# A change to a kernel

A Trainium2 kernel in raw Bass. Each change is traced through the code before it is run; then its result is given, and at the end why.

## The inputs

From the reference program:

~~~python
D_MODEL = 1024
BATCH = 1
SEQ = 512
DEPTH = 2
HEAD_DIM = 64
N_HEADS_A = 8
N_HEADS_B = 8
N_KV_HEADS_B = 2
DILATED_BRANCHES = ((128, 1), (512, 4), (2048, 16))
WINDOW_B = 128
REL_BUCKETS = 32
REL_MAX_DIST = 1024
N_REL_HEADS = N_HEADS_A + N_HEADS_B
D_ATTN_IN = (3 * N_HEADS_A + N_HEADS_B + 2 * N_KV_HEADS_B) * HEAD_DIM
D_ATTN_OUT = (N_HEADS_A + N_HEADS_B) * HEAD_DIM
RWKV_HEAD = 64
RWKV_HEADS = D_MODEL // RWKV_HEAD
DECAY_LORA = 64
AAA_LORA = 64
GATE_LORA = 128
D_FF = 4 * D_MODEL
N_ATTN_LAYERS = (DEPTH + 1) // 2
N_RWKV_LAYERS = DEPTH // 2
NORM_EPS = 1e-6
GN_EPS = 64e-5
NEG_INF = -1e30
F32 = jnp.float32
DEPTH_2 = 1
PLE_DIM = 256
S5_WIDTH = 512
S5_GROUP = 16
S5_GROUPS = S5_WIDTH // S5_GROUP
S5_STATE = 64
S5_DT_MIN = 1e-3
S5_DT_MAX = 1e-1
LRU_WIDTH = 1280
LRU_HEADS = 10
LRU_HEAD_DIM = LRU_WIDTH // LRU_HEADS
LRU_C = 8.0
CONV_WIDTH = 4
IN_COLS = 2 * S5_WIDTH + 2 * LRU_WIDTH + 2 * D_MODEL
_drawn_inputs = setup_inputs
def setup_inputs(seed=0):
    out = dict(first_inputs(seed))
    for name, value in second_inputs(seed + 1).items():
        if name != "x":
            out[name + "_2"] = value
    return out
def setup_inputs(seed=0):
    import zlib
    import numpy as np
    out = dict(_drawn_inputs(seed))
    spreads = {}
    factors = {'attn_sink': 8.0,
     'rk_gn_b': 4.613,
     'rk_w1': 5.709,
     'rk_w2': 6.013,
     's5_a_re_2': 64.0,
     's5_a_im_2': 37.576,
     's5_log_dt_2': 45.056,
     's5_b_re_2': 52.864,
     's5_b_im_2': 54.632,
     's5_c_re_2': 52.768,
     's5_c_im_2': 51.952,
     'conv_b_2': 5.697,
     'lru_b_a_2': 44.761,
     'lru_b_x_2': 8.0,
     'g_post_2': 2.849}
    for name, (base, spread) in spreads.items():
        noise = np.random.default_rng([zlib.crc32(name.encode()), seed]).standard_normal(out[name].shape)
        drawn = base * np.exp(spread * noise) if base else spread * noise
        out[name] = __import__('jax').numpy.asarray(drawn.astype(out[name].dtype))
    for name, factor in factors.items():
        out[name] = (out[name] * factor).astype(out[name].dtype)
    return out
~~~

## The kernel

This version passes the check below. Parts that the changes do not touch are left out, as marked.

~~~python
from contextlib import ExitStack
import numpy as np
import concourse.bass as bass
from concourse import mybir
P = 128
SEQ = 512
D = 1024
DT = D // P
FF = 4 * D
FT = FF // P
HEAD = 64
NORM_EPS = 1e-6
GN_EPS = 64e-5
NEG = -1e30
ARENA = 30800
UPB = 8
RING = 4
AHEAD = 2
BLOCK = UPB * P
CH = 64
# ... lines 21 to 24 left out
XT = S5W // P
# ... lines 26 to 35 left out
SINK_W = 3 * P + SEQ
# ... lines 37 to 44 left out
DENSE = [
    ("qk", 13, DT), ("v", 5, DT), ("attn_out", DT, DT),
    ("up0a", FT // 2, DT), ("down0a", DT, FT // 2), ("up0b", FT // 2, DT), ("down0b", DT, FT // 2),
    ("r", DT, DT), ("lora_w", 1, DT), ("k", DT, DT), ("lora_a", 1, DT), ("lora_g", 2, DT), ("rv", DT, DT), ("o", DT, DT),
    ("up1a", FT // 2, DT), ("down1a", DT, FT // 2), ("up1b", FT // 2, DT), ("down1b", DT, FT // 2),
    ("w_in", 2 * XT + 2 * LT + 2 * DT, DT), ("lru", 2 * LT, 1), ("glu", 2 * XT, XT), ("w_bs", DT, XT), ("w_bl", DT, LT), ("w_out", DT, DT), ("ple", DT, PLE // P), ("gate", DT, DT),
# ... lines 51 to 57 stand in the diff
    for name, n, k in DENSE:
        first_block[name], first_tile[name] = len(last_tile), tile
        units = n * k
        for b in range(-(-units // UPB)):
            last = min(units, (b + 1) * UPB) - 1
# ... lines 63 to 69 left out
FIRST_BLOCK, FIRST_TILE, LAST_TILE, SPLIT_COUNT, LEAD_COUNT = plan()
SHAPE = {name: (n, k) for name, n, k in DENSE}
NBLOCKS = len(LAST_TILE)
IN_TILES = ([("s5x", x) for x in range(XT)] + [("lrux", x) for x in range(LT)] + [("gs", x) for x in range(DT)]
# ... lines 74 to 79 stand in the diff
WIDE = 3
# ... lines 81 to 96 stand in the diff
_at = 0
for _name, _n in [("norm_g", 8 * DT), ("mu_prev", 6 * DT), ("mu_next", 6 * DT), ("k_k", DT), ("k_a", DT),
                  ("r_k", DT), ("gn_w", DT), ("gn_b", DT), ("w0", 2 * DT), ("a0", 2 * DT), ("g_pre", DT),
                  ("g_post", DT), ("a_re", ST), ("a_im", ST), ("log_dt", ST), ("s5_d", XT),
# ... lines 101 to 113 left out
def constants():
# ... lines 115 to 123 left out
    row, col = np.arange(CH)[:, None], np.arange(CH)[None, :]
# ... lines 125 to 152 left out
def program(nc, t, out):
    ctx = ExitStack()
    with ctx:
# ... lines 156 to 158 left out
        def sem(name):
            if name not in sems:
                sems[name] = ctx.enter_context(nc.semaphore(name))
            return sems[name]
        def rounded(name, buf, width, first=0, dtype=F32R):
            return nc.alloc_sbuf_tensor_at(name, [P, width], dtype, offset=nc.lookup_mloc(buf).addr + 4 * first)
# ... lines 165 to 172 left out
        sq = sb("sq", 2 * SEQ)
        spare = sb("spare", SEQ)
        small = sb("small", 64)
        der = sb("der", 6 * DT + DT + 8 * ST + 2 * LT)
        s5c = sb("s5c", ST * 2 * 32)
        arena = sb("arena", ARENA)
        ps = ctx.enter_context(nc.psum_tensor("ps", [P, 8 * SEQ], F32))
        lines_dram = nc.dram_tensor("bias_lines", [16, 2 * SEQ], F32)
        tables_dram = nc.dram_tensor("s5_tables", [ST, P, 2 * SEQ], F32)
        top = [0]
        def take(width):
            a = arena[:, top[0]:top[0] + width]
            top[0] += width
            assert top[0] <= ARENA, top[0]
            return a
        def take_rounded(name, width):
            take(width)
            return rounded(name, arena, width, top[0] - width)
# ... lines 191 to 193 left out
        def bank(b, width=SEQ):
            return ps[:, b * SEQ:b * SEQ + width]
        def out_bank(name, j):
            return bank(j if LEAD <= j < LED.get(name, 0) else (FIRST_TILE[name] + j) % 2)
        def tile(buf, i):
            return buf[:, bass.ts(i, SEQ)]
        def u_tile(i, shift=0):
            return u[:, bass.ds(i * PAD + 1 + shift, SEQ)]
        def u_lo_tile(i):
            return u_lo[:, bass.ds(i * PAD + 1, SEQ)]
        def col(name, i=0):
            return cols[:, bass.ds(COLS[name] + i, 1)]
        def const(name, i=0, width=P):
            return consts[:, CONSTS[name] + i * width:CONSTS[name] + (i + 1) * width]
        def square_tile(n, x):
# ... lines 209 to 215 stand in the diff
            return a.rearrange("p (c s) -> p c s", c=NCH)
        def columns_of_level(a, l, h):
            return a.rearrange("p (b h w) -> p b h w", h=2, w=1 << l)[:, :, h, :]
# ... lines 219 to 227 left out
        def derived(at, n=1):
            return der[:, at:at + n]
        wbuf = take(DT * SEQ)
# ... lines 231 to 235 left out
        bias = [take(SINK_W) for _ in range(4)]
# ... lines 237 to 243 left out
        attnT_lo = rounded("attnT_lo", arena, DT * SEQ, bias0 - DT * SEQ)
        attnT_hi = rounded("attnT_hi", arena, DT * SEQ, top[0] - DT * SEQ)
        s5_in = arena[:, bias0:bias0 + ST * 64]
        s5_t = [arena[:, bias0 + ST * (64 + 32 * n):bias0 + ST * (96 + 32 * n)] for n in range(2)]
# ... lines 248 to 254 stand in the diff
        top[0] = stage0
        rT = wbuf
        y_lo = rounded("y_lo", arena, DT * SEQ)
        k_mix_hi = rounded("k_mix_hi", arena, DT * SEQ, top[0])
# ... lines 259 to 270 left out
        mixes = [mix_r, kTr, mix_k, mix_r, vTr, mix_k]
        mix_parts = {0: (r_mix_hi, r_mix_lo), 2: (k_mix_hi, k_mix_lo)}
        top[0] = pair0
# ... lines 274 to 300 left out
        top[0] = stage0
        in_u_hi = rounded("in_u_hi", arena, DT * SEQ)
# ... lines 303 to 350 left out
        y_ready, y_taken = sem("y_ready"), sem("y_taken")
# ... lines 352 to 354 left out
        def _(sp):
# ... lines 356 to 399 left out
            def load_bias(i, half):
                for e in range(2):
                    head = i * 2 + e if half == 0 else i + 8 + 4 * e
                    src = bass.AP(lines_dram, head * (2 * SEQ), [[1, P], [1, SINK_W]])
# ... lines 404 to 429 left out
            sp.wait_ge(sem("sq_used"), means_before(9))
# ... lines 431 to 448 left out
        def _(pe):
# ... lines 450 to 509 left out
            def mean_square(n, x):
                pe.wait_ge(sem("sq_ready"), DT * n + x + 1)
# ... lines 512 to 526 stand in the diff
                def all_but_last(j):
                    if j == DT - 1:
                        pe.wait_ge(sem("sq_summed"), sums_before(n + 1))
# ... lines 530 to 535 stand in the diff
                        pe.wait_ge(sem("sq_summed"), sums_before(n + 1))
                        pe.wait_ge(sem("rms_ready"), n)
                        mean_columns(square_tile(n, 0), True, True)
# ... lines 539 to 541 left out
            def split_tile(n):
                def ready(x):
                    pe.wait_ge(sem("u_split"), DT * n + x + 1)
# ... lines 545 to 610 left out
            pe.wait_ge(y_taken, FIRST_TILE["attn_out"])
# ... lines 612 to 621 left out
            dense("attn_out", lambda x: (tile(attnT_hi, x), tile(attnT_lo, x)),
                  rhs_ready=lambda j, x: pe.wait_ge(sem("attn_split"), 2 * (x % 4) + x // 4 + 1) if j == 0 else None,
                  midway=summed_squares(1))
            mean_square(1, DT - 1)
            spread_root(1)
            def mlp(n, first_norm):
                def up(part, **kw):
                    dense(f"up{n}{part}", lambda x: (tile(mlp_u_hi, x), u_lo_tile(x)), **kw)
                def down(half, **kw):
                    dense(f"down{n}{'ab'[half]}", lambda x: (tile(mid_hi, x), tile(mid_lo, x)), rhs_ready=lambda j, x: (
                        pe.wait_ge(sem("mid_split"), FT * n + FT // 2 * half + x + 1) if j == 0 else None), **kw)
# ... lines 633 to 645 stand in the diff
                    pe.wait_ge(sem("kk_clamped"), x - 1)
                nc.tensor.matmul(bank(4 + x % 2), const("head_sum"), sq[:, x % 2 * SEQ:(x % 2 + 1) * SEQ],
                                 start=True, stop=True).then_inc(sem("kk_summed"), 1)
# ... lines 649 to 661 left out
            first, last = (lambda per, c=0: c), (lambda per, c=0: (DT - 1) * per + c)
# ... lines 663 to 669 left out
            for m, (name, _) in enumerate(MIXES):
                def mix_ready(x):
                    pe.wait_ge(sem("mixed"), DT * m + x + 1)
# ... lines 673 to 678 left out
                    pe.wait_ge(sem("mix_split"), DT * (m // 2) + x + 1)
# ... lines 680 to 701 left out
            def each_scored(d, F):
                for c in range(NCH):
                    for e in range(2):
                        rows, crossed, at = slice(e * HEAD, (e + 1) * HEAD), slice((1 - e) * HEAD, (2 - e) * HEAD), slice(c * CH, (c + 1) * CH)
# ... lines 706 to 710 left out
            def each_turned_al(d, F, v=None):
                for c in range(NCH):
                    for e in range(2):
                        rows, crossed, at = slice(e * HEAD, (e + 1) * HEAD), slice((1 - e) * HEAD, (2 - e) * HEAD), slice(c * CH, (c + 1) * CH)
# ... lines 715 to 720 left out
            def last_half(d, l):
                for c in range(NCH):
                    for e in range(2):
                        rows, crossed, at = slice(e * HEAD, (e + 1) * HEAD), slice((1 - e) * HEAD, (2 - e) * HEAD), slice(c * CH, (c + 1) * CH)
                        mm = nc.tensor.matmul(columns_of_level(B[d][rows, at], l, 1 - d), R[d]["TT"][rows, at],
                                              columns_of_level(R[d]["X"][rows, at], l, 1 - d), start=True, stop=True)
# ... lines 727 to 752 left out
            def pair(parity, n, prev, nxt):
# ... lines 754 to 796 left out
                            each_half(B[d], R[d]["TT"], R[d]["X"], l, 1 - d).then_inc(sem("dt_ready"), 1)
# ... lines 798 to 846 left out
                        mm = nc.tensor.matmul(O[d][rows, at], R[d]["S"][rows, at], F[d]["ro"][rows, at],
                                              start=False, stop=True, skip_group_check=True)
                    return mm
                def read_by_outputs(d):
                    for j in range(1, NCH):
                        _, at = of_step(j, d)
                        for e in range(2):
                            rows, crossed = slice(e * HEAD, (e + 1) * HEAD), slice((1 - e) * HEAD, (2 - e) * HEAD)
# ... lines 855 to 857 left out
                def step_matrices(d):
                    for j in range(1, NCH - 1):
                        _, at = of_step(j, d)
                        for e in range(2):
                            rows, crossed = slice(e * HEAD, (e + 1) * HEAD), slice((1 - e) * HEAD, (2 - e) * HEAD)
# ... lines 863 to 865 left out
                for d in range(2):
                    pe.wait_ge(sem("t_updated"), n(10, 2 * (LEVELS - 2) + d + 1))
                    pe.wait_ge(sem("inner_taken"), n(6, 3 + d))
                    for j in range(NCH):
                        c, at = of_step(j, d)
                        for e in range(2):
                            crossed = slice((1 - e) * HEAD, (2 - e) * HEAD)
# ... lines 873 to 915 left out
            out_variances(last)
            def last_outputs(x):
                pe.wait_ge(sem("y_split"), x + 1)
            dense("o", lambda x: (tile(y_hi, x), tile(y_lo, x)), lead=last_outputs, midway=summed_squares(5))
# ... lines 920 to 928 stand in the diff
                else:
                    pe.wait_ge(sem("s5_in_taken"), 4 * p)
                pe.wait_ge(y_taken, FIRST_TILE["w_in"] + max(p // 2 + 1, LED["w_in"]))
# ... lines 932 to 957 left out
            dense("w_in", lambda x: (tile(in_u_hi, x), u_lo_tile(x)), lead=split_tile(3), after=s5_slot)
# ... lines 959 to 970 left out
            dense("w_bs", lambda x: tile(s5g, x),
                  rhs_ready=lambda j, x: pe.wait_ge(y_taken, FIRST_TILE["glu"] + 2 * x + 2) if j == 0 else None)
            dense("w_bl", lambda x: tile(lrug, x),
                  rhs_ready=lambda j, x: pe.wait_ge(sem("lru_gated"), x + 1) if j == 0 else None)
            dense("w_out", lambda x: (tile(in_u_hi, x), tile(gs_lo, x)),
                  rhs_ready=lambda j, x: pe.wait_ge(sem("merged_split"), x + 1) if j == 0 else None, midway=summed_squares(9))
# ... lines 977 to 986 left out
        def _(act):
            def squares(n, x, src):
                if n % 2 == 0 and n not in FOLDED and x >= 2:
                    act.wait_ge(sem("sq_used"), means_before(n) + x - 1)
                nc.scalar.activation(square_tile(n, x), src, ACT.Square).then_inc(sem("sq_ready"), 1)
            def split_high(b, i=0, step=0):
                slot = slice(b % RING * BLOCK, (b % RING + 1) * BLOCK)
                act.wait_ge(landed[b % RING], i * (16 * step // RING) + 16 * (b // RING + 1))
# ... lines 995 to 1009 stand in the diff
                        act.wait_ge(sem("x_loaded"), 16)
                    else:
                        act.wait_ge(sem("h_ready"), (n // 2 - 1) * DT + x + 1)
                    if n in FOLDED:
                        g = col("norm_g", n * DT + x)
                        nc.scalar.activation(tile(mlp_u_hi, x), tile(h, x), ACT.Copy, scale=g).then_inc(sem("u_high"), 1)
                    squares(n, x, tile(h, x))
                if n not in FOLDED:
                    root_mean(n)
            def take_out(name, n, dst=wbuf, splits=0, splits_next=False):
                for x in range(DT):
# ... lines 1021 to 1024 left out
                    act.wait_ge(y_ready, FIRST_TILE[name] + x + 1)
                    squares(n, x, bank((FIRST_TILE[name] + x) % 2))
                    nc.scalar.activation(tile(dst, x), bank((FIRST_TILE[name] + x) % 2), ACT.Copy).then_inc(y_taken, 1)
# ... lines 1028 to 1030 left out
            def take_tile(name, x, dst, func=ACT.Copy, **kw):
                act.wait_ge(y_ready, FIRST_TILE[name] + x + 1)
                nc.scalar.activation(dst, out_bank(name, x), func, **kw).then_inc(y_taken, 1)
# ... lines 1034 to 1053 left out
            for x in range(DT):
# ... lines 1055 to 1060 left out
                nc.scalar.activation(by_block(tile(qT, x))[:, :, ::-1], by_block(bank((FIRST_TILE["qk"] + x) % 2)), ACT.Copy,
                                     scale=float(HEAD) ** -0.5).then_inc(y_taken, 1)
# ... lines 1063 to 1116 left out
            def mlp(n, first_norm):
# ... lines 1118 to 1130 left out
                for half, part in enumerate("ab"):
# ... lines 1132 to 1148 left out
                    for x in range(DT):
                        for b in range(b0 + 2 * x + AHEAD, b0 + 2 * x + 2 + AHEAD):
                            split_high(b)
                        if half == 0:
                            act.wait_ge(y_ready, t0 + x + 1)
                            nc.scalar.activation(tile(wbuf, x), bank((t0 + x) % 2), ACT.Copy).then_inc(y_taken, 1)
                            if n == 1:
                                for j in (2 * x, 2 * x + 1):
                                    turn_table(j)
# ... lines 1158 to 1173 stand in the diff
                    act.wait_ge(y_ready, FIRST_TILE["k"] + DT)
                at = MU0 + MIXES[m][1] * DT + x
                nc.scalar.activation(tile(mixes[m], x), u_tile(x), ACT.Copy, scale=der[:, at:at + 1]
                                     ).then_inc(sem("mix_started"), 1)
            def mix_high(m, x):
                act.wait_ge(sem("mixed"), m * DT + x + 1)
                nc.scalar.activation(tile(mix_parts[m][0], x), tile(mixes[m], x), ACT.Copy).then_inc(sem("mix_high"), 1)
# ... lines 1181 to 1191 stand in the diff
                for b in range(b0 + RING + early, b0 + wide + AHEAD):
                    split_high(b)
                for x in range(DT):
                    if wide <= x < DT - AHEAD:
                        split_high(b0 + x + AHEAD)
                    if after is not None and x >= DT - AHEAD:
                        split_high(FIRST_BLOCK[after] + x + AHEAD - DT)
                    take_tile(name, x, tile(dst, x))
                    if beside is not None:
                        beside(x)
            def k_mix_beside(x):
# ... lines 1203 to 1212 left out
            def kk_square(x):
                if x >= 2:
                    act.wait_ge(sem("kk_summed"), x - 1)
                nc.scalar.activation(sq[:, x % 2 * SEQ:(x % 2 + 1) * SEQ], tile(kTr, x), ACT.Square,
                                     scale=col("k_k", x)).then_inc(sem("kk_squared"), 1)
            def kk_root(x):
                act.wait_ge(sem("kk_clamped"), x + 1)
                nc.scalar.activation(tile(kk, x), tile(kk, x), ACT.Sqrt).then_inc(sem("kk_root"), 1)
# ... lines 1221 to 1234 left out
            def decays(n, F, d):
                act.wait_ge(sem("decay_scanned"), n(2, d + 1))
                nc.scalar.activation(F[d]["ka"], F[d]["ro"], ACT.Exp, scale=DECAY).then_inc(sem("decays_ready"), 1)
                act.wait_ge(sem("decays_ready"), n(4, 2 * d + 1))
                nc.scalar.activation(F[d]["ro"], F[d]["ro"], ACT.Exp, scale=-DECAY).then_inc(sem("decays_ready"), 1)
            def take_value(x):
# ... lines 1241 to 1249 stand in the diff
            take_split("k", kTr, None, lora_mixes_beside)
            mix_starts(5)
            take_tile("lora_a", 0, lo_a)
            act.wait_ge(y_taken, FIRST_TILE["lora_g"])
# ... lines 1254 to 1302 left out
            def pair(parity, n, prev, nxt):
# ... lines 1304 to 1344 left out
                for j in range(NCH - 1):
                    for d in range(2):
# ... lines 1347 to 1351 left out
                        nc.scalar.activation(R[d]["S"][:, to * CH:(to + 1) * CH], bank(4 * d + 1)[:, c * CH:(c + 1) * CH], ACT.Identity,
                                             scale=p_end[parity][d][:, c:c + 1]).then_inc(sem("state_ready"), 1)
# ... lines 1354 to 1368 left out
            out_squares(last)
            out_logs(last)
            out_inverses(last)
            y_high(last)
# ... lines 1373 to 1381 stand in the diff
                    for b in range(RING, LED["w_in"] + AHEAD):
                        split_high(FIRST_BLOCK["w_in"] + b)
                if LED["w_in"] <= n < len(IN_TILES) - AHEAD:
                    split_high(FIRST_BLOCK["w_in"] + n + AHEAD)
                act.wait_ge(y_ready, t0 + n + 1)
                src = out_bank("w_in", n)
                if name == "s5x":
                    nc.scalar.activation(tile(s5x, x), src, ACT.Copy).then_inc(y_taken, 1)
                elif name == "lrux":
                    nc.scalar.activation(lrux[:, x * LPAD + CONV - 1:(x + 1) * LPAD], src, ACT.Copy).then_inc(y_taken, 1)
                elif name in ("gs", "gl"):
                    nc.scalar.activation(tile(gs if name == "gs" else gl, x), src, ACT.Sigmoid).then_inc(y_taken, 1)
                else:
# ... lines 1395 to 1399 left out
                    nc.scalar.activation(sgt[k % 2], src, ACT.Sigmoid).then_inc(sem("silu_sigmoid"), 1)
# ... lines 1401 to 1406 left out
            act.wait_ge(sem("gelu_ready"), XT)
            for x in range(LT):
                act.wait_ge(y_ready, t0 + 2 * x + 1)
                nc.scalar.activation(rate[x], bank((t0 + 2 * x) % 2), ACT.Sigmoid, bias=col("b_a", x)).then_inc(y_taken, 1)
# ... lines 1411 to 1453 left out
            for x in range(DT):
                act.wait_ge(sem("h_ready"), 4 * DT + x + 1)
                nc.scalar.activation(tile(in_u_hi, x), tile(h, x), ACT.Copy).then_inc(sem("h_high"), 1)
# ... lines 1457 to 1459 left out
            for x in range(DT):
                act.wait_ge(y_ready, FIRST_TILE["gate"] + x + 1)
                if x >= 2:
                    act.wait_ge(sem("gated"), x - 1)
                nc.scalar.activation(sgt[x % 2], bank((FIRST_TILE["gate"] + x) % 2), ACT.Sigmoid).then_inc(y_taken, 1)
# ... lines 1465 to 1475 left out
        def _(dve):
            V_ = nc.vector
# ... lines 1478 to 1481 left out
            def link(ins):
                mark(ins)
# ... lines 1484 to 1494 stand in the diff
                dve.wait_ge(sem("rstd_ready"), n + 1)
                for x in range(DT + 2):
                    if x < DT:
                        scaled(g, x, tile(h, x), u_tile(x))
                    if split is not None and x >= 2:
                        dve.wait_ge(sem("u_high"), split * DT + x - 1)
                        V_.tensor_tensor(u_lo_tile(x - 2), u_tile(x - 2), tile(u_hi, x - 2).bitcast(F32), ALU.subtract
                                         ).then_inc(sem("u_split"), 1)
            def sum_square(n, x):
                dve.wait_ge(sem("sq_ready"), DT * n + x + 1)
                if x >= 2:
                    dve.wait_ge(sem("sq_summed"), sums_before(n) + x - 1)
                V_.tensor_tensor(square_tile(n, 0), square_tile(n, 0), square_tile(n, x), ALU.add
                                 ).then_inc(sem("sq_summed"), 1)
# ... lines 1509 to 1514 stand in the diff
                for x in range(DT + 2):
                    if x < DT:
                        scaled(g, x, tile(buf, x), tile(buf, x))
                    if 1 <= x <= DT:
                        dve.wait_ge(sem("normed"), normed_before(n) + x)
                        V_.tensor_tensor(tile(h, x - 1), tile(h, x - 1), tile(buf, x - 1), ALU.add
                                         ).then_inc(sem("h_ready"), 1)
                    if split is not None and x >= 2:
                        dve.wait_ge(sem("u_high"), split * DT + x - 1)
                        V_.scalar_tensor_tensor(out=u_lo_tile(x - 2), in0=tile(h, x - 2),
                                                scalar=col("norm_g", (n + 1) * DT + x - 2),
                                                in1=tile(mlp_u_hi, x - 2).bitcast(F32), op0=ALU.mult, op1=ALU.subtract
                                                ).then_inc(sem("u_split"), 1)
# ... lines 1528 to 1531 left out
            TT, TS, STT = V_.tensor_tensor, V_.tensor_scalar, V_.scalar_tensor_tensor
# ... lines 1533 to 1540 left out
            TS(th, th, PI_BELOW, -PI_BELOW, ALU.min, ALU.max).then_inc(sem("s5_angles"), 1)
# ... lines 1542 to 1625 left out
            def weights(n):
                r, at = n % 4, slice(SINK_AT, SINK_AT + key_width(n))
                dve.wait_ge(sem("p_ready"), n + 1)
                V_.reciprocal(small[:, 16 + r:17 + r], small[:, 8 + r:9 + r]).then_inc(sem("rden_ready"), 1)
                dve.wait_ge(sem("rden_ready"), n + 1)
                TS(p_sb[r][:, at], p_sb[r][:, at], small[:, 16 + r:17 + r], None, ALU.mult).then_inc(sem("p_scaled"), 1)
# ... lines 1632 to 1646 left out
            def phase(j):
# ... lines 1648 to 1650 left out
                iota = const("iota", 0, SEQ)
                link(TS(a, iota, der[:, PHH + j:PHH + j + 1], None, ALU.mult))
                link(TS(b, a, ROUND, -ROUND, ALU.add, ALU.add))
                link(TT(a, a, b, ALU.subtract))
# ... lines 1655 to 1661 stand in the diff
                    dve.wait_ge(sem("relu_ready"), i * 8 + (done + j + 1))
                    TT(mid[:, at], out_bank(f"up{n}{part}", j), relu[j % 2], ALU.mult).then_inc(y_taken, 1)
                def middle(part, j, i=0):
                    t0, done = FIRST_TILE[f"up{n}{part}"], n * FT + "ab".index(part) * FT // 2
                    at = bass.ds(i * (8 * SEQ) + j * SEQ, SEQ)
                    dve.wait_ge(y_taken, i * 8 + (t0 + j + 1))
                    TT(mid[:, at], mid[:, at], bank(6), ALU.mult).then_inc(sem("mid_ready"), 1)
                    dve.wait_ge(sem("mid_high"), i * 8 + (done + j + 1))
                    TT(mid_lo[:, at], mid[:, at], mid_hi[:, at].bitcast(F32), ALU.subtract).then_inc(sem("mid_split"), 1)
                for half, part in enumerate("ab"):
                    if half == 0:
                        for j in range(WIDE):
                            evacuate(part, j)
                        sum_squares(first_norm)
# ... lines 1676 to 1682 stand in the diff
                            if j == 8:
                                dve.wait_ge(sem("rstd_ready"), first_norm + 1)
                            for m in middles_beside(j):
                                middle(part, m)
                    else:
                        with dve.Fori(0, 2) as i:
                            for j in range(8):
                                evacuate(part, j, i)
                                middle(part, j, i)
                    if n == 1 and half == 0:
                        for j in range(ST):
                            phase(j)
# ... lines 1695 to 1727 stand in the diff
                    TS(tile(kk, n), bank(4 + n % 2), 1e-24, None, ALU.max).then_inc(sem("kk_clamped"), 1)
                if 1 <= n <= DT:
                    dve.wait_ge(sem("kk_root"), n)
                    V_.reciprocal(tile(kk, n - 1), tile(kk, n - 1)).then_inc(sem("kk_inverse"), 1)
# ... lines 1732 to 1739 left out
            def decay_sums(n, F, d):
                r = F[d]
                dve.wait_ge(sem("z_taken"), n(6, 1 + d))
                src, dst = (r["ka"], r["ro"]) if d == 0 else (r["ka"][:, ::-1], r["ro"][:, ::-1])
# ... lines 1744 to 1749 left out
            def decayed_kk(n, F, ends_at, d):
                r = F[d]
                to, at, first = [(slice(1, CH), slice(0, CH - 1), 0), (slice(0, CH - 1), slice(1, CH), CH - 1)][d]
                al, by = chunks(r["al"]), chunks(pair_tile(kk, n))
                dve.wait_ge(sem("decays_ready"), n(4, 2 * (d + 1)))
                V_.tensor_copy(ends_at[d], ends(r["ro"], d)).then_inc(sem("p_end_ready"), 1)
# ... lines 1756 to 1818 left out
                            V_.transpose(R[d]["TT"], R[d]["T"]).then_inc(sem("t_turned"), 1)
# ... lines 1820 to 1868 left out
            first, last = (lambda per, c=0: c), (lambda per, c=0: (DT - 1) * per + c)
# ... lines 1870 to 1881 left out
            for d in range(2):
                out_with_bonus(last, final, d)
            for d in range(2):
                out_gated(last, final, d)
            out_summed(last)
# ... lines 1887 to 1894 stand in the diff
                    return lrux[:, x * LPAD + n:x * LPAD + n + SEQ]
                part = conv_sum[x % 2]
                dve.wait_ge(y_taken, t0 + XT + x + 1)
# ... lines 1898 to 1942 left out
            for k in range(XT + LT):
                dst = tile(s5g, k) if k < XT else tile(lrug, k - XT)
# ... lines 1945 to 2034 left out
                G.tensor_copy(chunks(R[d]["TT"]), eye).then_inc(sem("tt_filled"), 1)
# ... lines 2036 to 2089 left out
def lay_out(**inputs):
# ... lines 2091 to 2102 left out
    w_in = units(a["w_in_2"][0])
# ... lines 2104 to 2111 left out
        for part, at in (("a", slice(0, half)), ("b", slice(half, FF))):
# ... lines 2113 to 2161 left out
~~~

## The check

Each version is built for the chip and then run in the instruction-level simulator with its race detector on. The run must end, and the outputs must be finite and agree with the reference within bounds. A version can fail by a data race, a semaphore race, a deadlock, NaN or inf, wrong values, a read of memory that it has not written, or a refusal by the build. The simulator fills memory that was never written with NaN and refuses most reads of bytes that still belong to an earlier tile.

## Change 1, to the kernel above

~~~diff
--- before.py
+++ after.py
@@ -51,7 +51,7 @@
 ]
 SPLIT = {"qk", "v", "attn_out", "r", "k", "o", "w_in", "up0a", "down0a", "up0b", "down0b", "up1a", "down1a", "up1b", "down1b",
          "w_out", "ple", "gate"}
-LED = {"up0a": 3, "r": 3, "k": 3, "up1a": 3, "w_in": 3}
+LED = {"up0a": 3, "r": 6, "k": 3, "up1a": 3, "w_in": 4}
 def plan():
     first_block, first_tile, last_tile, split_count, lead_count = {}, {}, [], [], {}
     tile = split = 0
@@ -74,6 +74,7 @@
             + [("gl", x) for x in range(DT)] + [("s5g", x) for x in range(XT)] + [("lrug", x) for x in range(LT)])
 IN_COLUMN = {"s5x": 0, "s5g": XT, "lrux": 2 * XT, "lrug": 2 * XT + LT, "gs": 2 * XT + 2 * LT, "gl": 2 * XT + 2 * LT + DT}
 FOLDED = (2, 6)
+JOINED = (3, 7)
 MIXES = [("r", 0), ("lora_w", 1), ("k", 2), ("lora_a", 4), ("lora_g", 5), ("rv", 3)]
 NORM_STEPS = 6
 LEAD = 2
@@ -81,16 +82,20 @@
 def normed_before(n):
     return DT * (n - sum(f < n for f in FOLDED))
 def means_before(n):
-    return sum(1 if f in FOLDED else 2 if f % 2 else DT for f in range(n))
+    return sum(1 if f in FOLDED else 6 if f in JOINED else 0 if f - 1 in JOINED else 2 if f % 2 else DT for f in range(n))
+def crossed_sum(x):
+    return 4 * x - 2 if x else 1
+def added_sums(x):
+    return 4 * x + 1
 def summed(n):
-    return DT - 1 if n in FOLDED else DT - 2 if n % 2 else 0
+    return DT - 1 if n in FOLDED else crossed_sum(DT - 1) + 1 if n in JOINED else DT - 2 if n % 2 else 0
 def sums_before(n):
     return sum(summed(f) for f in range(n))
 BLOCKS = SEQ // P
 GATED = 2 * DT + XT + LT
 S5_PAIRS = ST // 2
 def s5_in_after(p):
-    return XT - 1 + 3 * p
+    return max(XT - 1 + 3 * p, LED["w_in"])
 def s5_out_after(p):
     return XT + 4 + 3 * p
 COLS = {}
@@ -209,7 +214,19 @@
             if n in FOLDED:
                 return tile(wbuf, x)
             return u_tile(x) if n % 2 else sq[:, x % 2 * SEQ:(x % 2 + 1) * SEQ]
-        root, root_inverse = small[:, 48:48 + BLOCKS], small[:, 52:52 + BLOCKS]
+        def root(n):
+            at = 32 if n in JOINED else 57 if n - 1 in JOINED else 48
+            return small[:, at:at + BLOCKS]
+        def root_inverse(n):
+            at = 44 if n - 1 in JOINED else 52
+            return small[:, at:at + BLOCKS]
+        joined_square = small[:, 12:12 + BLOCKS]
+        def spread_bank(n):
+            return bank(7 if n - 1 in JOINED else 6)
+        def joined_tile(c, x):
+            return (u_tile(x), sq[:, min(x, 1) * SEQ:(min(x, 1) + 1) * SEQ], tile(by_gain, x))[c]
+        def joined_mean(c):
+            return bank(5)[:, (c - 1) * BLOCKS:c * BLOCKS] if c else bank(7)[:, 0:BLOCKS]
         def of_head(a, e):
             return a[e * HEAD:(e + 1) * HEAD, :]
         def chunks(a):
@@ -248,7 +265,8 @@
         tmp0 = bias0 + ST * 128
         top[0] = stage0
         mid, mid_lo, mid_hi = take_parts("mid", FT // 2 * SEQ)
-        mlp_u_hi = take_rounded("mlp_u_hi", DT * SEQ)
+        by_gain = take(DT * SEQ)
+        mlp_u_hi = rounded("mlp_u_hi", arena, DT * SEQ, top[0] - DT * SEQ)
         relu = [take(SEQ) for _ in range(2)]
         turn_a, turn_b = [take(SEQ) for _ in range(2)], [take(SEQ) for _ in range(2)]
         turn_cs = [take(2 * SEQ) for _ in range(2)]
@@ -512,15 +530,15 @@
                 if x == 0 and n:
                     pe.wait_ge(sem("rms_ready"), n)
                 mean_columns(square_tile(n, x), x == 0, x == DT - 1)
-            def mean_columns(squares, first, last):
+            def mean_columns(squares, first, last, out=bank(7)):
                 for b in range(BLOCKS):
-                    mm = nc.tensor.matmul(bank(7)[:, b:b + 1], squares[:, b * P:(b + 1) * P], const("mean", 0, 1),
+                    mm = nc.tensor.matmul(out[:, b:b + 1], squares[:, b * P:(b + 1) * P], const("mean", 0, 1),
                                           start=first and b == 0, stop=last and b == BLOCKS - 1)
                 mm.then_inc(sem("sq_used"), 1)
             def spread_root(n):
                 pe.wait_ge(sem("root_inverted"), n + 1)
                 for b in range(BLOCKS):
-                    mm = nc.tensor.matmul(bank(6)[:, b * P:(b + 1) * P], root_inverse[:, b:b + 1].to_broadcast([P, P]),
+                    mm = nc.tensor.matmul(spread_bank(n)[:, b * P:(b + 1) * P], root_inverse(n)[:, b:b + 1].to_broadcast([P, P]),
                                           const("ident"), start=True, stop=True)
                 mm.then_inc(sem("rstd_ready"), 1)
             def summed_squares(n):
@@ -530,6 +548,23 @@
                         pe.wait_ge(sem("rms_ready"), n)
                         mean_columns(square_tile(n, 0), True, False)
                 return all_but_last
+            def joined_sums(n):
+                def all_but_last(j):
+                    if j == DT - 1:
+                        pe.wait_ge(sem("sq_summed"), sums_before(n) + added_sums(DT - 2))
+                        pe.wait_ge(sem("rms_ready"), n)
+                        for c in range(3):
+                            mean_columns(joined_tile(c, 0), c < 2, False, joined_mean(c))
+                return all_but_last
+            def joined_roots(n):
+                pe.wait_ge(sem("sq_ready"), DT * n + 2 * DT - 1)
+                mean_columns(joined_tile(0, DT - 1), False, True, joined_mean(0))
+                pe.wait_ge(sem("sq_summed"), sums_before(n) + crossed_sum(DT - 1))
+                mean_columns(joined_tile(1, DT - 1), False, False, joined_mean(1))
+                pe.wait_ge(sem("sq_ready"), DT * n + 2 * DT)
+                mean_columns(joined_tile(2, DT - 1), False, True, joined_mean(2))
+                spread_root(n)
+                spread_root(n + 1)
             def folded_root(n):
                 def between(j):
                     if j == WIDE + 3:
@@ -633,13 +668,9 @@
                 up("a", lead=split_tile(n + 1), midway=folded_root(first_norm))
                 down(0, steps=4)
                 up("b", steps=2)
-                down(1, midway=summed_squares(first_norm + 1))
-                mean_square(first_norm + 1, DT - 1)
-                spread_root(first_norm + 1)
+                down(1, midway=joined_sums(first_norm + 1))
+                joined_roots(first_norm + 1)
             mlp(0, 2)
-            for x in range(DT):
-                mean_square(4, x)
-            spread_root(4)
             def head_norm(x):
                 pe.wait_ge(sem("kk_squared"), x + 1)
                 if x >= 2:
@@ -920,9 +951,6 @@
             mean_square(5, DT - 1)
             spread_root(5)
             mlp(1, 6)
-            for x in range(DT):
-                mean_square(8, x)
-            spread_root(8)
             def s5_in(p):
                 if p == 0:
                     pe.wait_ge(sem("s5b_landed"), 16)
@@ -995,15 +1023,21 @@
                 nc.scalar.activation(ring_hi[:, slot], ring[:, slot], ACT.Copy).then_inc(sem("weights_high"), 1)
             def split_u_high(n, u_hi):
                 for x in range(DT):
-                    act.wait_ge(sem("normed"), normed_before(n) + x + 1)
+                    if n - 1 in JOINED:
+                        act.wait_ge(sem("normed"), normed_before(n - 1) + min(2 * x + 3, 2 * DT))
+                    else:
+                        act.wait_ge(sem("normed"), normed_before(n) + x + 1)
                     nc.scalar.activation(tile(u_hi, x), u_tile(x), ACT.Copy).then_inc(sem("u_high"), 1)
             def load_root():
                 nc.scalar.activation(small[:, 56:57], const("eps", 3, 1), ACT.Sqrt)
             def root_mean(n):
-                act.wait_ge(sem("sq_used"), means_before(n + 1))
+                act.wait_ge(sem("sq_used"), means_before(n) + 4 if n in JOINED else means_before(n + 1))
                 if n:
                     act.wait_ge(sem("root_inverted"), n)
-                nc.scalar.activation(root, bank(7)[:, 0:BLOCKS], ACT.Sqrt, bias=const("eps", 0, 1)).then_inc(sem("rms_ready"), 1)
+                nc.scalar.activation(root(n), bank(7)[:, 0:BLOCKS], ACT.Sqrt, bias=const("eps", 0, 1)).then_inc(sem("rms_ready"), 1)
+            def joined_root(n):
+                act.wait_ge(sem("sq_summed"), sums_before(n))
+                nc.scalar.activation(root(n), joined_square, ACT.Sqrt).then_inc(sem("rms_ready"), 1)
             def pre_norm(n):
                 for x in range(DT):
                     if n == 0:
@@ -1158,16 +1192,19 @@
                         else:
                             act.wait_ge(y_taken, t0 + x + 1)
                             squares(first_norm + 1, x, tile(wbuf, x))
+                            g = col("norm_g", (first_norm + 1) * DT + x)
+                            nc.scalar.activation(joined_tile(2, x), tile(wbuf, x), ACT.Square, scale=g).then_inc(sem("sq_ready"), 1)
                             if x == DT - 2:
                                 load_root()
                 root_mean(first_norm + 1)
+                joined_root(first_norm + 2)
             mlp(0, 2)
             split_high(FIRST_BLOCK["r"] + AHEAD)
-            pre_norm(4)
+            split_high(FIRST_BLOCK["r"] + AHEAD + 1)
             act.wait_ge(sem("mu_ready"), 1)
             def mix_start(m, x):
                 if m == 0:
-                    act.wait_ge(sem("normed"), normed_before(4) + x + 1)
+                    act.wait_ge(sem("normed"), normed_before(3) + 2 * x + 2)
                 if x == 0 and m in (3, 4):
                     act.wait_ge(y_ready, FIRST_TILE["r"] + DT)
                 if x == 0 and m == 5:
@@ -1181,11 +1218,11 @@
             def mix_starts(m):
                 for x in range(DT):
                     mix_start(m, x)
-                    if m == 0 and x >= 2:
-                        mix_high(m, x - 2)
-                if m == 0:
-                    mix_high(m, DT - 2)
-                    mix_high(m, DT - 1)
+                    if m == 0:
+                        mix_high(m, x)
+                        b = RING + x - DT // 2
+                        if RING <= b < LED["r"]:
+                            split_high(FIRST_BLOCK["r"] + b)
             def take_split(name, dst, after, beside=None, early=0):
                 b0 = FIRST_BLOCK[name]
                 wide = LED[name]
@@ -1241,9 +1278,8 @@
                 take_tile("rv", x, tile(vTr, x))
             first, last = (lambda per, c=0: c), (lambda per, c=0: (DT - 1) * per + c)
             mix_starts(0)
-            split_high(FIRST_BLOCK["r"] + AHEAD + 1)
             mix_starts(1)
-            take_split("r", rT, "k", k_mix_beside)
+            take_split("r", rT, "k", k_mix_beside, max(LED["r"] - RING, 0))
             split_high(FIRST_BLOCK["k"] + AHEAD)
             take_tile("lora_w", 0, lo_w, ACT.Tanh)
             split_high(FIRST_BLOCK["k"] + AHEAD + 1)
@@ -1373,9 +1409,8 @@
             take_out("o", 5, kTr, splits=AHEAD)
             mlp(1, 6)
             split_high(FIRST_BLOCK["w_in"] + AHEAD)
-            pre_norm(8)
+            split_high(FIRST_BLOCK["w_in"] + AHEAD + 1)
             split_u_high(8, in_u_hi)
-            split_high(FIRST_BLOCK["w_in"] + AHEAD + 1)
             t0 = FIRST_TILE["w_in"]
             for n, (name, x) in enumerate(IN_TILES):
                 if n == 0:
@@ -1484,11 +1519,11 @@
                 dve.wait_ge(sem("param_step"), steps[0])
             def inverse_root(n):
                 dve.wait_ge(sem("rms_ready"), n + 1)
-                if n:
+                if n and n - 1 not in JOINED:
                     dve.wait_ge(sem("rstd_ready"), n)
-                V_.reciprocal(root_inverse, root).then_inc(sem("root_inverted"), 1)
-            def scaled(g, x, src, dst):
-                V_.scalar_tensor_tensor(out=dst, in0=src, scalar=col(g[0], g[1] + x), in1=bank(6),
+                V_.reciprocal(root_inverse(n), root(n)).then_inc(sem("root_inverted"), 1)
+            def scaled(g, x, src, dst, by=bank(6)):
+                V_.scalar_tensor_tensor(out=dst, in0=src, scalar=col(g[0], g[1] + x), in1=by,
                                         op0=ALU.mult, op1=ALU.mult).then_inc(sem("normed"), 1)
             def pre_norm(n, g, split=None, u_hi=None):
                 inverse_root(n)
@@ -1509,6 +1544,40 @@
             def sum_squares(n):
                 for x in range(1, summed(n) + 1):
                     sum_square(n, x)
+            def crossed(n, x):
+                dve.wait_ge(y_taken, FIRST_TILE["down0b" if n == 3 else "down1b"] + x + 1)
+                if x >= 2:
+                    dve.wait_ge(sem("sq_summed"), sums_before(n) + added_sums(x - 1))
+                V_.scalar_tensor_tensor(out=joined_tile(1, x), in0=tile(wbuf, x), scalar=col("norm_g", n * DT + x), in1=tile(h, x),
+                                        op0=ALU.mult, op1=ALU.mult).then_inc(sem("sq_summed"), 1)
+            def joined_added(n, x):
+                dve.wait_ge(sem("sq_ready"), DT * n + 2 * x + 2)
+                dve.wait_ge(sem("sq_summed"), sums_before(n) + crossed_sum(x))
+                for c in range(3):
+                    V_.tensor_tensor(joined_tile(c, 0), joined_tile(c, 0), joined_tile(c, x), ALU.add
+                                     ).then_inc(sem("sq_summed"), 1)
+            def joined_inverses(n):
+                inverse_root(n)
+                dve.wait_ge(sem("sq_used"), means_before(n + 1))
+                dve.wait_ge(sem("root_inverted"), n + 1)
+                s, by = joined_square, root_inverse(n)
+                link(V_.tensor_tensor(s, joined_mean(2), by, ALU.mult))
+                link(V_.scalar_tensor_tensor(out=s, in0=joined_mean(1), scalar=2.0, in1=s, op0=ALU.mult, op1=ALU.add))
+                link(V_.tensor_tensor(s, s, by, ALU.mult))
+                link(V_.tensor_tensor(s, s, root(n - 1), ALU.add))
+                V_.tensor_scalar(s, s, NORM_EPS, None, ALU.max).then_inc(sem("sq_summed"), 1)
+                inverse_root(n + 1)
+                dve.wait_ge(sem("rstd_ready"), n + 1)
+            def branch_scaled(n, x):
+                scaled(("norm_g", n * DT), x, tile(wbuf, x), tile(wbuf, x))
+            def branch_added(n, x, normed):
+                dve.wait_ge(sem("normed"), normed_before(n) + normed)
+                V_.tensor_tensor(tile(h, x), tile(h, x), tile(wbuf, x), ALU.add).then_inc(sem("h_ready"), 1)
+            def next_scaled(n, g, x):
+                if x == 0:
+                    dve.wait_ge(sem("rstd_ready"), n + 2)
+                dve.wait_ge(sem("h_ready"), n // 2 * DT + x + 1)
+                scaled(g, x, tile(h, x), u_tile(x), spread_bank(n + 1))
             def post_norm(n, g, buf=wbuf, split=None):
                 inverse_root(n)
                 dve.wait_ge(sem("rstd_ready"), n + 1)
@@ -1655,7 +1724,7 @@
                 link(STT(out=a, in0=iota, scalar=der[:, PHL + j:PHL + j + 1], in1=a, op0=ALU.mult, op1=ALU.add))
                 link(TS(b, a, ROUND, -ROUND, ALU.add, ALU.add))
                 TT(a, a, b, ALU.subtract).then_inc(sem("s5_phase"), 1)
-            def mlp(n, first_norm, g):
+            def mlp(n, first_norm):
                 def evacuate(part, j, i=0):
                     t0, done = FIRST_TILE[f"up{n}{part}"], n * FT + "ab".index(part) * FT // 2
                     at = bass.ds(i * (8 * SEQ) + j * SEQ, SEQ)
@@ -1676,7 +1745,7 @@
                         for j in range(WIDE, WIDE + 3):
                             evacuate(part, j)
                         dve.wait_ge(sem("sq_used"), means_before(first_norm + 1))
-                        TS(root, bank(7)[:, 0:BLOCKS], NORM_EPS, None, ALU.add).then_inc(sem("rms_ready"), 1)
+                        TS(root(first_norm), bank(7)[:, 0:BLOCKS], NORM_EPS, None, ALU.add).then_inc(sem("rms_ready"), 1)
                         inverse_root(first_norm)
                         for j in range(WIDE + 3, FT // 2):
                             evacuate(part, j)
@@ -1695,33 +1764,50 @@
                 t0 = FIRST_TILE[f"down{n}b"]
                 for x in range(DT):
                     if x >= 2:
-                        sum_square(first_norm + 1, x - 1)
+                        joined_added(first_norm + 1, x - 1)
                     dve.wait_ge(y_ready, t0 + x + 1)
                     TT(tile(wbuf, x), tile(wbuf, x), bank((t0 + x) % 2), ALU.add).then_inc(y_taken, 1)
-                post_norm(first_norm + 1, ("norm_g", (g + 1) * DT))
-            mlp(0, 2, 2)
-            inverse_root(4)
-            dve.wait_ge(sem("rstd_ready"), 5)
+                    crossed(first_norm + 1, x)
+                joined_inverses(first_norm + 1)
+            mlp(0, 2)
             dve.wait_ge(sem("pads_zeroed"), 2)
             def mix_low(m, x):
                 dve.wait_ge(sem("mix_high"), DT * (m // 2) + x + 1)
                 high, low = mix_parts[m]
                 TT(tile(low, x), tile(mixes[m], x), tile(high, x).bitcast(F32), ALU.subtract).then_inc(sem("mix_split"), 1)
+            def mix_back(m, c, x):
+                dve.wait_ge(sem("mix_started"), m * DT + x + 1)
+                STT(out=tile(mixes[m], x), in0=u_tile(x, -1), scalar=col("mu_prev", c * DT + x),
+                    in1=tile(mixes[m], x), op0=ALU.mult, op1=ALU.add).then_inc(sem("mix_half"), 1)
+            def mix_ahead(m, c, x):
+                dve.wait_ge(sem("mix_half"), m * DT + x + 1)
+                STT(out=tile(mixes[m], x), in0=u_tile(x, 1), scalar=col("mu_next", c * DT + x),
+                    in1=tile(mixes[m], x), op0=ALU.mult, op1=ALU.add).then_inc(sem("mixed"), 1)
+            for y in range(DT + 2):
+                if y < DT:
+                    branch_scaled(3, y)
+                if y >= 2:
+                    mix_low(0, y - 2)
+                if 1 <= y <= DT:
+                    mix_back(0, 0, y - 1)
+                if y < DT:
+                    branch_added(3, y, 2 * y + 1)
+                if 1 <= y <= DT:
+                    mix_ahead(0, 0, y - 1)
+                if y < DT:
+                    next_scaled(3, ("norm_g", 4 * DT), y)
             for m, (_, c) in enumerate(MIXES):
-                for y in range(DT + 1 + (m == 0) + 2 * (m in (0, 2))):
-                    x = y - (m == 0)
-                    if m == 0 and y < DT:
-                        scaled(("norm_g", 4 * DT), y, tile(h, y), u_tile(y))
-                    if 0 <= x < DT:
-                        dve.wait_ge(sem("mix_started"), m * DT + x + 1)
-                        STT(out=tile(mixes[m], x), in0=u_tile(x, -1), scalar=col("mu_prev", c * DT + x),
-                            in1=tile(mixes[m], x), op0=ALU.mult, op1=ALU.add).then_inc(sem("mix_half"), 1)
+                if m == 0:
+                    continue
+                for x in range(DT + 1 + 2 * (m == 2)):
+                    if x < DT:
+                        mix_back(m, c, x)
                     if 1 <= x <= DT:
-                        dve.wait_ge(sem("mix_half"), m * DT + x)
-                        STT(out=tile(mixes[m], x - 1), in0=u_tile(x - 1, 1), scalar=col("mu_next", c * DT + x - 1),
-                            in1=tile(mixes[m], x - 1), op0=ALU.mult, op1=ALU.add).then_inc(sem("mixed"), 1)
-                    if m in (0, 2) and x >= 3:
+                        mix_ahead(m, c, x - 1)
+                    if m == 2 and x >= 3:
                         mix_low(m, x - 3)
+                if m == 2:
+                    mix_low(m, DT - 1)
             for n in range(DT + 2):
                 if n < DT:
                     dve.wait_ge(sem("kk_summed"), n + 1)
@@ -1887,8 +1973,19 @@
             y_low(last)
             sum_squares(5)
             post_norm(5, ("norm_g", 5 * DT), kTr, split=2)
-            mlp(1, 6, 6)
-            pre_norm(8, ("g_pre", 0), 3, in_u_hi)
+            mlp(1, 6)
+            branch_scaled(7, 0)
+            for y in range(DT + 1):
+                if y < DT:
+                    branch_added(7, y, max(2 * y, 1))
+                if y + 1 < DT:
+                    branch_scaled(7, y + 1)
+                if y < DT:
+                    next_scaled(7, ("g_pre", 0), y)
+                if y >= 1:
+                    dve.wait_ge(sem("u_high"), 3 * DT + y)
+                    TT(u_lo_tile(y - 1), u_tile(y - 1), tile(in_u_hi, y - 1).bitcast(F32), ALU.subtract
+                       ).then_inc(sem("u_split"), 1)
             t0 = FIRST_TILE["w_in"]
             def convolve(x):
                 def tap(n):
~~~

### Trace

1. The diff, hunk by hunk:
 - LED: `r` 3→6 (banks 2..5) and `w_in` 3→4 (banks 2, 3).
 - JOINED = (3, 7), with new count formulas for `sq_used` and `sq_summed`; `s5_in_after` is clamped by LED.
 - Helpers: `root(n)`, `root_inverse(n)`, `joined_square` (small columns), `spread_bank` (6 or 7), `joined_tile` (u, sq, by_gain), `joined_mean` (banks 7, 5).
 - `by_gain` aliases `mlp_u_hi`.
 - PE: `joined_sums`, `joined_roots`; the mean squares of norms 4 and 8 go.
 - ACT: `split_u_high` waits, `root_mean`, `joined_root`, gained squares, order of mix 0, weight splits.
 - DVE: `crossed`, `joined_added`, `joined_inverses`, branch/next helpers; the mix loops and the w_in input loop are rewritten.

2. `sq_used`. `joined_sums` gives 3 and `joined_roots` gives 3, so 6, as `means_before` says; norm 4 gives 0. `root_mean(3)` waits for +4, which is three first sums plus the second mean in bank 7. That closes the ACT read of bank 7. The remaining two go to bank 5.

3. `sq_summed` for n=3. crossed(0) gives 1; crossed(1) gives 2; joined_added(1) gives 5; crossed(2) gives 6; added(6) gives 25; crossed(7) gives 26; the final `ALU.max` gives 27. `crossed_sum(7)+1` is 27. Does crossed(x) overwrite the second half of sq too early? It waits for `added_sums(x - 1)`, after the add that read it. Closed.

4. `sq_ready`: ACT makes 16 increments from 24 to 40, exactly the space of norms 3 and 4. joined_added(1) waits for 28, both squares of tile 1. PE's last waits are 39 and 40. Closed.

5. PSUM bank 5: joined_mean(1) opens with start=True at b=0 and clears the bank's bits. joined_mean(2) then writes columns 4..7 with start=False and overwrites, since its bits are clear; this is the first idiom in the Trainium skill's PSUM page. DVE reads bank 5 after `means_before(n + 1)`. One PSUM tensor input per instruction is kept.

6. Arithmetic: Q·r, plus 2C, times r, plus `root(n - 1)`. That root holds mean(h²)+eps from `TS(root(first_norm), bank(7)..., NORM_EPS...)`. The result is the mean square of h + r·g·w plus eps. Small columns 32..35, 44..47, 52..60 and 12..15 are disjoint, and `small` has 64. Correct.

7. `rms_ready`/`root_inverted`: inverse_root(3) waits rms 4; joined_root makes rms 5 after sum 27; inverse_root(4) makes root_inverted 5, so both spreads can go. `next_scaled` at x=0 waits `rstd_ready` 5, which also covers PE's reads of u tiles 0 and 7. No cycle.

8. `normed` for n=3, base 16: branch 0 is 1, next 0 is 2, branch 7 is 15, next 7 is 16. `2*y+1` and `2*x+2` match. For n=7, base 40: branch 0 is 1, branch 1 is 2, next 0 is 3, branch 2 is 4, next 7 is 16. The waits `max(2*y, 1)` and `min(2*x+3, 16)` match. `in_u_hi` lies at arena offset 0, as wbuf appears to; ACT writes tile x only after next_scaled(x), which waited for branch_added(x). Closed.

9. Mix 0 and the ring. DVE at y=1 does mix_back(0) after `mix_started` 1, then mix_ahead(0); ACT's mix_high(0,0) waits for `mixed` 1; mix_low(0,0) comes at y=2. ACT splits r blocks 4 and 5 at x=4 and 5. With an x-major lead of six tiles, block 0 holds units 0..7 and is finished after x=1, so its slot can be refilled. The layout and release lines are left out. `take_split` continues with blocks 6 and 7 through early=2, making 8 in all.

10. w_in: blocks 0..3 are split before tile 0, 4 and 5 at n=0, then n+2 from n=4. s5_in(0) moves to tile 4 and waits for four taken tiles, so banks 2 and 3 are released. Bank 7, read by next_scaled, is also free then, because w_in needed every `u_split`. `sp` waits on `means_before(9)`, now reached earlier; the load behind it is left out.

11. The DVE loop for later mixes. For m=2 the range is `DT + 1 + 2 * (m == 2)` = 11, so x=0..10. `if m == 2 and x >= 3: mix_low(m, x - 3)` runs x=3 for tile 0, x=6 for tile 3, and x=10 for tile 7. All eight lows are therefore done, and `mix_split` stands at 8+8 = 16. Does the following `if m == 2: mix_low(m, DT - 1)` supply a missing tile? It does not: it issues tile 7 a second time. The old loop also ended at x=10 for m=2, so no tile was missing there either.

12. What the second tile 7 does. Its wait is `mix_high` ≥ 8+7+1 = 16, already met by the first. It writes `tile(low, 7)` of k_mix_lo again and raises `mix_split` to 17. PE's wait is `DT * (m // 2) + x + 1`, at x=7 and m=2 equal to 16. The first mix_low(2,7) meets that. PE may then read k_mix_lo tile 7 in the k matmuls while DVE rewrites it.

13. Could another wait order that pair? The PE threshold for k would have to be 17, or something later in DVE would have to be waited for. The printed lead wait stops at 16, and the k outputs depend on weights and bank takes by ACT, none of which follows the 17th increment. The DVE queue orders its two writes with each other but not with PE. The bytes written are equal, so values would stay right, but the access is unordered.

14. Weighing: count formulas, roots, PSUM sums and aliases close. The ring for six led tiles is only a possible fault, since its lines are out of view. The repeated `mix_low(2, 7)` is an unordered DVE write against PE reads of the same SBUF tile on every schedule. The forecast is that the race detector reports this first.

Verdict before the run: it fails with a data race (chance of passing: 12 in 100).

### Result

The version failed with a data race.

~~~text
RaceCondition: Single-core race (core 0)
READ(arena) without proper synchronization with prior op WRITE(k_mix_lo_62) which is DVE instruction #649, but this READ is only synchronized with DVE instructions through #646.
Prior Instruction I-20223 : DVE TensorTensor wait:S[mix_high]>=16 out=[dt.float32r@k_mix_lo_62_set+3584:[[4096, 128], [1, 512]]] in=[dt.float32@arena_set+26880:[[30800, 128], [1, 512]], dt.float32@k_mix_hi_58_set+3584:[[4096, 128], [1, 512]]] op=AluOpType.subtract  update:S[mix_split]++1
Current Instruction I-20225 : DVE TensorTensor wait:S[mix_high]>=16 out=[dt.float32r@k_mix_lo_62_set+3584:[[4096, 128], [1, 512]]] in=[dt.float32@arena_set+26880:[[30800, 128], [1, 512]], dt.float32@k_mix_hi_58_set+3584:[[4096, 128], [1, 512]]] op=AluOpType.subtract  update:S[mix_split]++1
~~~

## Trying a fix

Step 11 found the repeat: I-20223 and I-20225 are both mix_low(2, 7), with mix_high>=16. The clash is DVE with DVE: the second reads arena bytes that #649 wrote as k_mix_lo, synchronized only through #646. The repair must issue tile 7 once; deleting the extra call does that.

~~~diff
--- before.py
+++ after.py
@@ -1807,6 +1807,4 @@
                     if m == 2 and x >= 3:
                         mix_low(m, x - 3)
-                if m == 2:
-                    mix_low(m, DT - 1)
             for n in range(DT + 2):
                 if n < DT:
~~~

The range of 11 still issues tiles 0 to 7 at x=3 to x=10, so `mix_split` ends at 16, the largest count the printed PE wait needs, and no second instruction reads the tile after its low part is written. The later stages now run for the first time: the k lead, the second joined norm and the four led tiles of `w_in`. The load of `sp` behind `means_before(9)` is out of view and is the main remaining risk. Chance of passing: 80 in 100.

The patched version passed the check.

The pass confirms that one `mix_low` per tile is enough and that the k lead, the second joined norm and the four led `w_in` tiles hold in the simulator; the patched version was not run on a chip. The patch cures the fault, adds no order and gives up no overlap and no intended part of the change. The `mix_low(0, y - 2)` loop already issues each tile once, so it needs no mend.

## Why change 1 failed

The rule is in the Trainium skill's VectorE page: issue order does not protect a read after a write on VectorE, and here no wait that covers the first instruction's write and no explicit drain stood between the two. Before the change each low part was computed once, so no later `mix_low` read the bytes again.

The low part shares bytes with its source in `mixes[2]`, so the subtraction can be done only once. On a chip the read may be stale; even if ordered, the second pass would subtract the high part again (not run).

The trace in hindsight. Step 11 decided it: eight lows are done by x = 10, and the added call repeats tile 7. The lines were found, but the accesses that clash were not.

Step 13 is false at "The bytes written are equal, so values would stay right": the read overlaps the earlier write, so the second subtraction has a changed input. Its "The DVE queue orders its two writes with each other" is false too: the second instruction is synchronized only through #646, so the queue leaves the first write, #649, unordered with it, and the step leaves out the second instruction's read.

Step 14's "against PE reads" names another pair than the one reported. The PE overlap in step 12 is likely, was not reported, and is gone from the patched version.

The pass of the patched version settles, for the simulator, the doubts of steps 9 and 10, which rested on left-out lines.

To carry over. When a rewritten loop gains a tail call, list the indices that the loop already issued, and check whether the repeated instruction writes over its own input; issue order on VectorE does not protect that read.
